# A change to a kernel

A Trainium2 kernel in raw Bass. Each change is traced through the code before it is run; then its result is given, and at the end why.

## The inputs

From the reference program:

~~~python
D_MODEL = 1024
BATCH = 1
SEQ = 256
DEPTH = 2
HEAD_DIM = 64
D_RNN = D_MODEL // 2
H_RNN = D_RNN // HEAD_DIM
RNN_BLOCK = D_RNN // H_RNN
CONV_W = 4
RG_C = 8.0
H_FOX = (D_MODEL // 2) // HEAD_DIM
FOX_W = H_FOX * HEAD_DIM
H_SB = D_MODEL // HEAD_DIM
SB_W = H_SB * HEAD_DIM
D_FF = 11 * D_MODEL // 4
Q_BLOCK = 128
RMS_EPS = 1e-6
N_EVEN = (DEPTH + 1) // 2
N_ODD = DEPTH // 2
HY_IN = 2 * D_RNN + 3 * FOX_W + H_FOX
HY_MIX = D_RNN + FOX_W
GRID_W = 64
CTX_LEN = 256
A_HEADS = 8
A_KV_HEADS = 2
A_WINDOW = 128
A_BLOCK = 128
B_HEADS = 8
NA_ROWS = 8
NA_COLS = 16
QA_W = A_HEADS * HEAD_DIM
KVA_W = A_KV_HEADS * HEAD_DIM
QKVB_W = B_HEADS * HEAD_DIM
EVEN_SPLITS = (QA_W, QA_W + KVA_W, QA_W + 2 * KVA_W, QA_W + 2 * KVA_W + QKVB_W, QA_W + 2 * KVA_W + 2 * QKVB_W)
EVEN_IN = QA_W + 2 * KVA_W + 3 * QKVB_W
EVEN_OUT = (A_HEADS + B_HEADS) * HEAD_DIM
C_HEADS = 16
C_Q_RANK = 384
C_KV_RANK = 256
C_NOPE = 64
C_ROPE = 32
C_V = 64
C_IN = C_Q_RANK + C_KV_RANK + C_ROPE
def setup_inputs(seed=0):
    out = dict(first_inputs(seed))
    for name, value in second_inputs(seed + 1).items():
        if name != "x":
            out[name + "_2"] = value
    return out
def setup_inputs(seed=0):
    import zlib
    import numpy as np
    out = dict(_drawn_inputs(seed))
    spreads = {}
    factors = {'rg_conv_b': 2.921,
     'rg_gate_b': 8.0,
     'fox_qk_norm': 4.707,
     'norm_mix_2': 8.0,
     'a_q_norm_2': 8.0,
     'a_k_norm_2': 8.0,
     'a_sink_2': 8.0,
     'b_q_norm_2': 8.0,
     'b_k_norm_2': 8.0,
     'b_rpb_2': 8.0,
     'o_qa_norm_2': 8.0,
     'o_kva_norm_2': 7.807,
     'o_qn_nope_2': 8.0,
     'o_qn_rope_2': 8.0,
     'o_kn_nope_2': 8.0,
     'o_kn_rope_2': 8.0}
    for name, (base, spread) in spreads.items():
        noise = np.random.default_rng([zlib.crc32(name.encode()), seed]).standard_normal(out[name].shape)
        drawn = base * np.exp(spread * noise) if base else spread * noise
        out[name] = jnp.asarray(drawn.astype(out[name].dtype))
    for name, factor in factors.items():
        out[name] = (out[name] * factor).astype(out[name].dtype)
    return out
~~~

## The kernel

This version passes the check below. Parts that the changes do not touch are left out, as marked.

~~~python
from contextlib import ExitStack
import numpy as np
import concourse.bass as bass
from concourse import mybir
ALU = mybir.AluOpType
ACT = mybir.ActivationFunctionType
F32 = mybir.dt.float32
F32R = mybir.dt.float32r
AX_X = mybir.AxisListType.X
P = 128
D = 1024
DC = D // P
T = 256
TJ = 2 * T
# ... lines 15 to 17 left out
FH = FC // 2
# ... lines 19 to 22 left out
SLOT = 16 * P
MQ, MR = 96, 32
GRID = 64
NA_COLS = 16
# ... lines 27 to 45 left out
def build(nc, ap):
    with ExitStack() as ctx:
        def sb(name, shape, dt=F32):
            return ctx.enter_context(nc.sbuf_tensor(name, shape, dt))
        def sem(name):
            return ctx.enter_context(nc.semaphore(name))
        x = sb("x_res", [P, DC, TJ])
        hh = sb("h_hi", [P, DC, TJ], F32R)
        hl = sb("h_lo", [P, DC, TJ], F32R)
# ... lines 55 to 57 left out
        scr = sb("scratch", [P, 4096])
        small = sb("small", [P, 64])
        vecs = sb("vecs", [P, NV])
        base_c = sb("base_c", [P, 2 * P + 2])
        mods = sb("mods", [P, 96, 2])
        gmod = sb("gmod", [P, 6, DC])
# ... lines 64 to 66 left out
        n_sq = n_blk[:, 0:TJ].rearrange("p (a b) -> p a b", a=2)
        n_acc, n_root, n_inv, n_add = (n_blk[:, k * T:(k + 1) * T] for k in range(2, 6))
# ... lines 69 to 79 left out
        psum = ctx.enter_context(nc.psum_tensor("psum", [P, 8, 512], F32))
        ident, mean_w, ada_sel = base_c[:, 0:P], base_c[:, P:2 * P], base_c[:, 2 * P:2 * P + 2]
# ... lines 82 to 103 left out
        mlp_r, mlp_g = cs3(512), cs3(512)
# ... lines 105 to 130 left out
        e_sq = n_blk[:, 0:2 * TJ].rearrange("p (a b) -> p a b", a=2)
        e_row = n_blk[:, 2 * TJ:3 * TJ]
# ... lines 133 to 145 left out
        cos_m, sin_m, rot_m, l_mean, l_eps = cd(T), cd(T), cd(P), cd(2), cd(2)
# ... lines 147 to 152 stand in the diff
        vecs_loaded = sem("vecs_loaded")
        lat_loaded = [sem(f"lat_loaded{i}") for i in range(4)]
        ctx_loaded = sem("ctx_loaded")
        x_new = sem("x_new")
# ... lines 157 to 171 left out
        ada_in = sem("ada_in")
        hi_ready = sem("hi_ready")
        lo_ready = sem("lo_ready")
        gemm_done = sem("gemm_done")
        bank_free = sem("bank_free")
# ... lines 177 to 180 left out
        h_ready = sem("h_ready")
# ... lines 182 to 196 left out
        e_bias_ready, e_roped = sem("e_bias_ready"), sem("e_roped")
# ... lines 198 to 211 stand in the diff
        def pick(t, i, cols):
            if isinstance(i, int):
# ... lines 214 to 221 left out
            def n(self, name, by=0):
                self.k[name] = self.k.get(name, 0) + by
                return self.k[name]
# ... lines 225 to 242 left out
        def even_steps():
# ... lines 244 to 252 left out
            for c in range(8):
                for t in range(2):
                    steps.append(dict(kind="l", c=c, base=0, L=TJ, jobs=[(m, t, 0) for m in range(2)], group=16 + c,
                                      first=t == 0, last=t == 1))
# ... lines 257 to 259 left out
        def even_order():
# ... lines 261 to 268 stand in the diff
                    yield "root", 0
# ... lines 270 to 361 left out
        lat_first = {("cq", 0), ("cq", 2), ("kv", 1), ("qr", 0), ("qn", 0), ("k", 0), ("qn", 2), ("v", 0)}
# ... lines 363 to 392 left out
                def body(i, base=p, first=first, load=load):
                    for j in range(2):
                        load(2 * i + first + j, (base + j) % 2)
# ... lines 396 to 433 left out
        def _(act):
# ... lines 435 to 442 left out
            def hi_next(rel, i, per_iter, e, w, between=None):
                base = pos.p + rel + 1
                if not isinstance(i, int) or base + per_iter * i <= LAST_PANEL:
                    hi(base % 2, base // 2 + i * (per_iter // 2) + 1, e, w, between)
            def square(c):
                n = pos.n("sqn", 1)
                wait(act, n_acc_done, 8 * ((n - 1) // 8) + c - 1)
                nc.scalar.activation(n_sq[:, c % 2, :], x[:, c, 0:T], ACT.Square).then_inc(n_sq_made, 1)
# ... lines 451 to 456 stand in the diff
                square(c + 1)
# ... lines 458 to 464 stand in the diff
                        leads = lead if isinstance(i, int) and i == 0 and j == 0 else None
# ... lines 466 to 472 stand in the diff
                    loop(act, n - 1, body, peel)
                    body(n - 1, True)
# ... lines 475 to 479 left out
            def swiglu(i, j):
# ... lines 481 to 483 left out
                act.wait_ge(bank_free, pos.u + 2 * i + j + 3)
                nc.scalar.activation(flat(gh, (2 * i + j) * T, T), ffn_g[:, j, :], ACT.Copy).then_inc(g_hi_done, 1)
            def ffn(f, lead):
                stage(11, 2, 1, 2, swiglu, peel=1, lead=lead)
# ... lines 488 to 496 stand in the diff
# ... lines 497 to 499 left out
            def norm(n):
                ask(ACT.Sqrt, row_t[:, 0:n], row_t[:, 0:n])
            def softmax_jobs(jobs):
                base = pos.n("jobs")
                for k in range(len(jobs) + 2):
                    if k < len(jobs):
                        j, job = base + k, jobs[k]
                        L = job["L"]
# ... lines 508 to 516 left out
                    if k >= 2:
                        j, job = base + k - 2, jobs[k - 2]
                        L = job["L"]
# ... lines 520 to 554 left out
            def even():
# ... lines 556 to 562 stand in the diff
                        unit_of[k] = pos.u
                        pos.u += 1
                        pos.e += 1
                    elif what == "sum":
                        act.wait_ge(bank_free, unit_of[k + (k >= 5)] + 3)
                        wait(act, e_sq_used, sums - 1)
                        nc.scalar.activation(e_sq[:, sums % 2, :], e_qk[:, k, :], ACT.Square).then_inc(e_sq_made, 1)
                        sums += 1
                    elif what == "root":
                        rows = (10, 16)[k]
                        act.wait_ge(e_sq_used, (5, 13)[k])
                        nc.scalar.activation(e_row[0:rows, :], psum[0:rows, 7, :], ACT.Sqrt,
                                             bias=small[0:rows, 40:41]).then_inc(e_rooted, 1)
# ... lines 576 to 580 left out
                    elif what == "out":
# ... lines 582 to 594 stand in the diff
                            n = LAT_SQ[what, k]
                            w = T if what == "cq" else TJ
                            act.wait_ge(gemm_done, pos.e + 1)
                            act.wait_ge(e_sq_used, EVEN_SQ + n - 2)
                            nc.scalar.activation(e_sq[:, n % 2, 0:w], psum[:, pos.u % 2, 0:w],
                                                 ACT.Square).then_inc(l_sq_made, 1)
# ... lines 601 to 611 left out
                    elif what == "root":
# ... lines 613 to 620 left out
                        else:
                            act.wait_ge(e_sq_used, EVEN_SQ + LAT_SQ["qn", 3])
                            nc.scalar.activation(l_row[0:32, :], psum[0:32, 6, 0:T], ACT.Sqrt,
                                                 bias=l_eps[0:32, 0:1]).then_inc(e_rooted, 1)
# ... lines 625 to 629 left out
                    elif what == "out":
# ... lines 631 to 638 stand in the diff
                square(c)
# ... lines 640 to 642 left out
            for f in range(4):
# ... lines 644 to 668 left out
                elif f == 2:
                    for what, k in stick_order():
# ... lines 671 to 674 left out
                        elif what == "out":
                            stage(1, 1, 4, 4)
                        else:
# ... lines 678 to 693 stand in the diff
            pos = Pos()
# ... lines 695 to 700 left out
            def step(ins):
                after(do(ins))
# ... lines 703 to 708 left out
            def lo_next(rel, i, per_iter, w=SLOT):
                base = pos.p + rel + 1
                lo(base % 2, base + per_iter * i, w)
# ... lines 712 to 716 left out
            def stage(n, per_iter, ev, units, evac, peel=0, last=False, w=SLOT):
                def body(i, last_turn=False):
                    for j in range(per_iter):
                        at_end = last_turn and j == per_iter - 1
                        if not (at_end and last):
                            lo_next(j, i, per_iter, SLOT if at_end else w)
                        evac(i, j)
                if last or w < SLOT:
                    loop(dve, n - 1, body, peel)
                    body(n - 1, True)
                else:
                    loop(dve, n, body, peel)
                pos.p += n * per_iter
                pos.e += ev * n * per_iter
                pos.u += units * n
# ... lines 732 to 791 left out
            def inverse_norm():
                dve.wait_ge(n_rooted, pos.n("root", 1))
                V.reciprocal(n_inv, n_root).then_inc(n_inv_done, 1)
                dve.wait_ge(n_inv_done, pos.n("root"))
            def inverse_columns():
                dve.wait_ge(n_turned, pos.n("turned", 1))
                step(V.tensor_copy(small[:, 16:18].unsqueeze(2),
                                   psum[:, 7, T:T + 16].rearrange("p (a b) -> p a b", a=2)[:, :, 0:1]))
# ... lines 800 to 805 stand in the diff
                        c = q // 2
                        dve.wait_ge(gemm_done, pos.e + q + 1)
                        V.scalar_tensor_tensor(n_add, psum[:, (pos.u + c) % 2, 0:T], 0.25, n_inv, ALU.mult,
                                               ALU.mult).then_inc(bank_free, 1)
                        freed(pos.u + c)
                        V.tensor_tensor(x[:, c, 0:T], x[:, c, 0:T], n_add, ALU.add).then_inc(x_new, 1)
                        dve.wait_ge(x_new, pos.n("xn", 1))
                        if gain:
# ... lines 814 to 821 stand in the diff
# ... lines 822 to 824 left out
            def pair_out(k, u, gain):
                xs = x[:, 2 * k:2 * k + 2, 0:T]
                V.tensor_tensor(xs, psum[:, u % 2, :].rearrange("p (a b) -> p a b", a=2), xs, ALU.add).then_inc(bank_free, 1)
# ... lines 828 to 867 left out
            def norm(parts, factor, halves):
                n = parts[0].shape[1]
                squares(parts)
                root(P, n, factor)
                for cols, gain, shift, c0 in halves:
                    for c in range(0, len(parts), 2):
                        some = range(c, min(c + 2, len(parts)))
                        tmps = [tmp_buf[:, (pos.n("tmp", 1) - 1) % 4, :] for k in some]
                        ks = [do(V.scalar_tensor_tensor(t, parts[k][:, cols], gain(k), row_t[:, cols],
                                                        ALU.mult, ALU.mult)) for k, t in zip(some, tmps)]
                        for k, kk, t in zip(some, ks, tmps):
                            after(kk)
                            split(c0 + k, cols, t, shift(k) if shift else None)
                dve.wait_ge(h_ready, pos.n("h"))
# ... lines 882 to 943 left out
            def evac_copies(copies, e, by=None):
                dve.wait_ge(gemm_done, e)
                for n, (dst, src) in enumerate(copies):
                    ins = V.tensor_copy(dst, src) if by is None else V.tensor_tensor(dst, src, by, ALU.mult)
                    if n == len(copies) - 1:
                        ins.then_inc(bank_free, 1)
                freed(pos.u)
                pos.u += 1
                pos.e += 1
# ... lines 953 to 1125 left out
            def mod(layer, what, c, who):
                return mods[:, 48 * layer + 8 * what + c, who:who + 1]
            def derive(layer, which, name, who, slot):
# ... lines 1129 to 1141 stand in the diff
                for who in range(2 if joint else 1):
                    cols = slice(T * who, T * who + T)
# ... lines 1144 to 1198 left out
            def even():
# ... lines 1200 to 1204 left out
                def place(n):
                    b = n % 2
                    if n <= 4:
                        return lambda s: (e_qk[:, n, :], psum[:, s, :])
                    if n == 5:
                        return lambda s: (a_v[:, :, :], psum[:, s, :].rearrange("p (a b) -> p a b", a=4))
                    if n <= 13:
                        return lambda s: (e_qk[:, n - 1, :], psum[:, s, :])
# ... lines 1213 to 1220 stand in the diff
                    elif what == "b":
# ... lines 1222 to 1244 left out
                    elif what == "out":
# ... lines 1246 to 1257 stand in the diff
                V.tensor_copy(flat(gh, dst, 512), mlp_g[:]).then_inc(ffn_seq, 1)
                dve.wait_ge(ffn_seq, fs + 2)
# ... lines 1260 to 1266 stand in the diff
                        k = 4 * i + 2 * j + m
                        relu2((pos.u + m) % 2, pos.e + k + 1, pos.u + k, k * 512, fb + 2 * k, gb + k + 1)
                stage(4, 2, 2, 4, evac)
                pos.n("fseq", 32)
# ... lines 1271 to 1284 stand in the diff
                    if j % 2:
                        k = 2 * i + j // 2
                        bank = (pos.u + j // 2) % 2
# ... lines 1288 to 1293 left out
                        V.scalar_tensor_tensor(xs, psum[:, bank, 0:T], g, xs, ALU.mult, ALU.add).then_inc(bank_free, 1)
                        freed(pos.u + k)
                stage(4, 4, 1, 2, evac_out, last=True)
# ... lines 1297 to 1302 stand in the diff
                    freed(pos.u)
                    pos.u += 1
                    pos.e += 1
                for what, k in latent_order():
# ... lines 1307 to 1352 left out
# ... lines 1353 to 1358 stand in the diff
                            xs = x[:, c, 0:T]
# ... lines 1360 to 1365 stand in the diff
            ffn(1, lambda c: vec("ffn_norm", 2 * DC + c))
# ... lines 1367 to 1383 stand in the diff
# ... lines 1384 to 1397 left out
            def bank(u):
                pe.wait_ge(bank_free, u + 1)
            def stage(n, per_iter, ev, units, work, peel=0):
                def body(i):
                    for j in range(per_iter):
                        work(i, j, panel(j, i, per_iter))
                loop(pe, n, body, peel)
                pos.p += n * per_iter
                pos.e += ev * n * per_iter
                pos.u += units * n
            def wtile(s, k, c, width):
                a = k * width + c * P
                return wh[s][:, a:a + P], wl[s][:, a:a + P]
# ... lines 1411 to 1436 left out
            def ffn(f):
# ... lines 1438 to 1451 left out
                def out_of(i, j, s):
# ... lines 1453 to 1465 left out
                    if f == 3 and j == 1:
# ... lines 1467 to 1473 stand in the diff
                wait(pe, ada_copied, k)
# ... lines 1475 to 1486 left out
            def sums(tables, n, rows, last_rows=None):
                u = pos.n("su", 1)
                wait(pe, small_free, u - 6)
                out = psum[0:rows, 2 + (u - 1) % 6, 0:n]
                for k, t in enumerate(tables):
                    q = pos.n("sq", 1)
                    pe.wait_ge(sq_ready, q)
                    ins = mm(out, t, sq_buf[0:t.shape[0], (q - 1) % 2, 0:n], start=k == 0, stop=k == len(tables) - 1)
                    ins.then_inc(sq_used, 1)
                pe.wait_ge(sq_used, pos.n("sq"))
                pe.sem_inc(small_done, 1)
            def small_out():
# ... lines 1499 to 1507 stand in the diff
                for c, (m, w) in enumerate(parts):
# ... lines 1509 to 1539 left out
            def unit():
                bank(pos.u)
                b = pos.u % 2
                pos.u += 1
                pos.e += 1
                return psum[:, b, :]
            def take():
                s = panel(0, 0, 1)
                pos.p += 1
                return s
# ... lines 1550 to 1643 left out
            def stick():
                u0 = pos.u
                for what, k in stick_order():
# ... lines 1647 to 1665 left out
                            ins.then_inc(gemm_done, 1)
# ... lines 1667 to 1672 stand in the diff
                            [(*wtile(s, k, m, 2 * P), hh[:, k, :], hl[:, k, :]) for k in range(DC)]
                            ).then_inc(gemm_done, 1)
# ... lines 1675 to 1728 left out
            def step_slot(k, first, end):
# ... lines 1730 to 1732 left out
                    step_turn(k - 1)
# ... lines 1734 to 1743 stand in the diff
                            out = unit()
# ... lines 1745 to 1793 left out
                    elif what == "out":
# ... lines 1795 to 1800 left out
                        for kk in range(4):
                            if k == 8:
                                pe.wait_ge(st_y, 8 + 2 * kk + 2)
                            w_hi, w_lo = wtile(s, kk, k % 4, TJ)
                            mm(out, w_hi, y_hi[:, kk, :], start=kk == 0, stop=False)
# ... lines 1806 to 1813 stand in the diff
                    product(psum[:, (pos.u + j) % 2, :],
# ... lines 1815 to 1827 stand in the diff
# ... lines 1828 to 1830 left out
                    for k in range(16):
                        a, g0 = k * P, (half * 16 + k) * T
                        first, last = half == 0 and k == 0, half == 1 and k == 15
                        mm(out, wh[s][:, a:a + P], g_both[:, :, g0:g0 + T], start=first, stop=False)
                        ins = mm(out[:, 0:T], wl[s][:, a:a + P], gh[:, g0:g0 + T], start=False, stop=last)
# ... lines 1836 to 1850 stand in the diff
                        if (what, k) == ("qr", 0):
                            pe.wait_ge(bank_free, pos.u + 2)
# ... lines 1853 to 1950 left out
# ... lines 1951 to 1965 stand in the diff
# ... lines 1966 to 1983 left out
        ins = []
# ... lines 1985 to 1987 left out
        outs = []
# ... lines 1989 to 2040 left out
    two = lambda a: np.concatenate([a, a])[:, None]
# ... lines 2042 to 2097 left out
    who = np.zeros((P, 2), np.float32)
# ... lines 2099 to 2119 left out
    for first, n in ((0, 5), (5, 8)):
# ... lines 2121 to 2123 left out
    cq = np.arange(GRID)
    c0 = np.clip(cq - NA_COLS // 2, 0, GRID - NA_COLS)
# ... lines 2126 to 2160 left out
~~~

## The check

Each version is built for the chip and then run in the instruction-level simulator with its race detector on. The run must end, and the outputs must be finite and agree with the reference within bounds. A version can fail by a data race, a semaphore race, a deadlock, NaN or inf, wrong values, a read of memory that it has not written, or a refusal by the build. The simulator fills memory that was never written with NaN and refuses most reads of bytes that still belong to an earlier tile.

## Change 1, to the kernel above

~~~diff
--- before.py
+++ after.py
@@ -147,6 +147,26 @@
         NCM = cd.n
         cq_of = lambda t, c: t[:, c * T:(c + 1) * T]
         kv_of = lambda t, c: t[:, 3 * T + c * TJ:3 * T + (c + 1) * TJ]
+        b_diag = scr[:, 2560:3072].rearrange("p (a b) -> p a b", a=4)
+        b_t = scr[:, 3072:4096].rearrange("p (a b) -> p a b", a=4)
+        NORMS = [dict(layer=0, which=0, name="norm_mix", cols=slice(T, TJ), slot=0, adds=7, r_bank=6,
+                      items=[(c, 1) for c in range(DC)],
+                      sq=[scr[:, 1792 + T * n:1792 + T * n + T] for n in range(2)], acc=scr[:, 2304:2304 + T]),
+                 dict(layer=0, which=0, name="norm_mix", cols=slice(0, T), slot=0, adds=7, r_bank=6,
+                      items=[(c, 0) for c in range(DC)], sq=[n_sq[:, n, :] for n in range(2)], acc=n_acc),
+                 dict(layer=0, which=1, name="norm_mlp", cols=slice(0, TJ), slot=2, adds=7, r_bank=6,
+                      items=[(c, w) for c in range(DC) for w in range(2)], sq=[e_sq[:, n, :] for n in range(2)], acc=e_row),
+                 dict(layer=1, which=0, name="norm_mix", cols=slice(0, TJ), slot=4, adds=7, r_bank=3,
+                      items=[(c, w) for w in range(2) for c in range(DC)], sq=[e_sq[:, n, :] for n in range(2)], acc=e_row),
+                 dict(layer=1, which=1, name="norm_mlp", cols=slice(0, T), slot=0, adds=6, r_bank=6,
+                      items=[(c, 0) for c in range(DC)], sq=[e_sq[:, n, 0:T] for n in range(2)], acc=e_row[:, 0:T])]
+        for n, job in enumerate(NORMS):
+            job["tiles"] = (job["cols"].stop - job["cols"].start) // P
+            job["bank"] = 6 - job["tiles"]
+            job["n_acc"] = sum(j["adds"] for j in NORMS[0:n])
+            job["n_item"] = sum(len(j["items"]) for j in NORMS[0:n])
+            job["n_diag"] = sum(j["tiles"] for j in NORMS[0:n])
+        who_cols = lambda w: slice(T * w, T * w + T)
         def vec(name, i=0, rows=P):
             return vecs[0:rows, VOFF[name] + i:VOFF[name] + i + 1]
         base_loaded = sem("base_loaded")
@@ -198,14 +218,18 @@
         st_scored, st_shifted, st_exp = sem("st_scored"), sem("st_shifted"), sem("st_exp")
         st_prob, st_turned, st_turn_in = sem("st_prob"), sem("st_turned"), sem("st_turn_in")
         st_out, st_y = sem("st_out"), sem("st_y")
+        b_sq_made, b_acc_done, b_summed, b_rooted = sem("b_sq_made"), sem("b_acc_done"), sem("b_summed"), sem("b_rooted")
+        b_diag_made, b_spread, b_t_made, b_hi_made = (sem("b_diag_made"), sem("b_spread"), sem("b_t_made"),
+                                                      sem("b_hi_made"))
+        hl_ready, hc_ready = sem("hl_ready"), sem("hc_ready")
         stored = sem("stored")
         def wait(eng, s, v):
             if isinstance(v, int) and v <= 0:
                 return
             eng.wait_ge(s, v)
         def loop(eng, n, body, peel):
-            if peel:
-                body(0)
+            for i in range(int(peel)):
+                body(i)
             if n > peel:
                 with eng.Fori(int(peel), n) as i:
                     body(i)
@@ -261,8 +285,10 @@
             def unit(n):
                 yield "a", n
                 yield "b", n
+            yield "first", 0
             for n in range(8):
-                yield from unit(n)
+                if n > 1:
+                    yield from unit(n)
                 if n in (1, 2, 3, 4, 5, 7):
                     yield "sum", n - 1 if n < 6 else n - 2
                 if n == 5:
@@ -451,6 +477,9 @@
             def square_one(c):
                 act.wait_ge(x_new, pos.n("xn", 1))
                 square(c)
+            def lat_square(c):
+                act.wait_ge(x_new, pos.n("xn", 1))
+                b_square(1, c)
             def square_pair(c, u):
                 act.wait_ge(bank_free, u + 3)
                 square(c)
@@ -458,7 +487,25 @@
             def square_root():
                 act.wait_ge(n_summed, pos.n("root", 1))
                 nc.scalar.activation(n_root, psum[:, 7, 0:T], ACT.Sqrt, bias=small[:, 40:41]).then_inc(n_rooted, 1)
-            def stage(n, per_iter, ev, units, extra=None, peel=0, last=False, w=SLOT, lead=None):
+            def b_square(n, c):
+                job = NORMS[n]
+                wait(act, b_acc_done, job["n_acc"] + min(c - 1, job["adds"]))
+                nc.scalar.activation(job["sq"][c % 2], x[:, c, job["cols"]], ACT.Square).then_inc(b_sq_made, 1)
+            def b_root(n):
+                job = NORMS[n]
+                act.wait_ge(b_summed, n + 1)
+                nc.scalar.activation(small[:, 16:16 + job["tiles"]].unsqueeze(2),
+                                     psum[:, job["bank"]:job["bank"] + job["tiles"], 0:1], ACT.Sqrt,
+                                     bias=small[:, 40:41]).then_inc(b_rooted, 1)
+            def b_hi(n, items):
+                job = NORMS[n]
+                for i in items:
+                    (c, w), g = job["items"][i], job["n_item"] + i
+                    col = 48 * job["layer"] + 24 * job["which"] + c
+                    act.wait_ge(b_t_made, g + 1)
+                    nc.scalar.activation(hh[:, c, who_cols(w)], b_t[:, g % 4, :], ACT.Identity,
+                                         bias=mods[:, col, w:w + 1]).then_inc(b_hi_made, 1)
+            def stage(n, per_iter, ev, units, extra=None, peel=0, last=False, w=SLOT, lead=None, then=None):
                 def body(i, last_turn=False):
                     for j in range(per_iter):
                         at_end = last_turn and j == per_iter - 1
@@ -466,7 +513,7 @@
                         if not (at_end and last):
                             hi_next(j, i, per_iter, pos.e + ev * (per_iter * i + j), SLOT if at_end else w, leads)
                         if leads:
-                            square_root()
+                            (then or square_root)()
                         if extra:
                             extra(i, j)
                 if last or w < SLOT:
@@ -488,9 +535,18 @@
                 pos.n("unit", 22)
                 for q in range(16):
                     between = None
-                    if f < 3 and q % 2 == 0 and q:
-                        between = lambda c=q // 2 - 1: square_one(c)
+                    if q % 2 == 0 and q:
+                        between = lambda c=q // 2 - 1: square_one(c) if f < 3 else lat_square(c)
                     hi_next(q, 0, 1, pos.e + q, SLOT if q == 15 else FH * P, between)
+                    if f == 3 and q < 4:
+                        if q == 0:
+                            act.wait_ge(ctx_loaded, 16)
+                        b_square(0, 2 * q)
+                        b_square(0, 2 * q + 1)
+                    if f == 3 and q == 4:
+                        b_root(0)
+                    if f == 3 and 7 <= q <= 14:
+                        b_hi(0, (q - 7,))
                 pos.p += 16
                 pos.e += 16
                 pos.u += 8
@@ -556,7 +612,15 @@
                 sums = 0
                 unit_of = {}
                 for what, k in even_order():
-                    if what == "a":
+                    if what == "first":
+                        lat_square(7)
+                        hi_next(0, 0, 1, pos.e, SLOT, lambda: b_root(1))
+                        b_hi(1, range(DC))
+                        pos.p += 1
+                        unit_of[0], unit_of[1] = pos.u, pos.u + 1
+                        pos.u += 2
+                        pos.e += 2
+                    elif what == "a":
                         if k % 2 == 0:
                             hi_next(0, 0, 1, pos.e, SLOT)
                             pos.p += 1
@@ -582,13 +646,24 @@
                         if k % 4 == 0:
                             hi_next(0, 0, 1, pos.e, SLOT)
                             pos.p += 1
+                        if k == 8:
+                            nc.scalar.preload_act_table_set("sqrt_and_others")
+                        if k > 8:
+                            act.wait_ge(bank_free, pos.u + 2)
+                            b_square(2, k - 9)
                         pos.u += 1
                         pos.e += 1
+                act.wait_ge(bank_free, pos.u + 2)
+                b_square(2, 7)
             def latent():
                 unit_of = {}
                 for what, k in latent_order():
                     if what in ("cq", "kv", "kr", "qr", "qn", "k", "v"):
-                        if (what, k) in lat_first:
+                        if (what, k) == ("cq", 0):
+                            hi_next(0, 0, 1, pos.e, SLOT, lambda: b_root(3))
+                            b_hi(3, range(2 * DC))
+                            pos.p += 1
+                        elif (what, k) in lat_first:
                             hi_next(0, 0, 1, pos.e, SLOT)
                             pos.p += 1
                         if what in ("cq", "kv"):
@@ -631,8 +706,17 @@
                         if k % 2 == 0:
                             hi_next(0, 0, 1, pos.e, SLOT)
                             pos.p += 1
+                        if k == 4:
+                            nc.scalar.preload_act_table_set("sqrt_and_others")
+                        if k > 4:
+                            act.wait_ge(bank_free, pos.u + 2)
+                            b_square(4, 2 * (k - 5))
+                            b_square(4, 2 * (k - 5) + 1)
                         pos.u += 1
                         pos.e += 1
+                act.wait_ge(bank_free, pos.u + 2)
+                b_square(4, 6)
+                b_square(4, 7)
             hi(0, 1, 0, SLOT)
             for c in range(DC - 1):
                 act.wait_ge(lat_loaded[c // 2], 16)
@@ -678,16 +762,20 @@
                             stick_pair(k)
                     for m in range(3):
                         square_pair(2 * m, pos.u - 4 + m)
-            norm(TJ)
             even()
-            norm(TJ)
-            for _ in range(2):
-                stage(4, 2, 2, 4)
-                stage(4, 2, 1, 2)
-            norm(TJ)
+            def final_square(i, j):
+                c = 2 * i + j
+                if c:
+                    act.wait_ge(bank_free, pos.u + c + 2)
+                    b_square(3, c - 1)
+            stage(4, 2, 2, 4, peel=1, lead=lambda: b_root(2), then=lambda: b_hi(2, range(2 * DC)))
+            stage(4, 2, 1, 2)
+            stage(4, 2, 2, 4)
+            stage(4, 2, 1, 2, extra=final_square, peel=4)
+            act.wait_ge(bank_free, pos.u + 2)
+            b_square(3, 7)
             latent()
-            norm(T)
-            stage(8, 2, 1, 2)
+            stage(8, 2, 1, 2, peel=1, lead=lambda: b_root(4), then=lambda: b_hi(4, range(DC)))
             stage(4, 4, 1, 2, last=True)
         @block.vector
         def _(dve):
@@ -800,6 +888,13 @@
             def ffn_out(f, gain):
                 for q in range(16):
                     lo_next(q, 0, 1, SLOT if q == 15 else FH * P)
+                    if f == 3 and q == 0:
+                        dve.wait_ge(ada_in, 24)
+                        b_gains(0)
+                    if f == 3 and q < 4:
+                        b_add(0, 2 * q)
+                        if q < 3:
+                            b_add(0, 2 * q + 1)
                     if f == 3 and q % 4 == 1:
                         ada_copy(44 + q // 4)
                     if q % 2:
@@ -814,8 +909,17 @@
                             prepare(c, gain(c))
                             if c:
                                 accumulate(c - 1)
+                        elif c:
+                            b_add(1, c - 1)
                     if f == 3 and q % 4 == 3:
                         ada_evac(44 + q // 4)
+                    if f == 3 and q == 5:
+                        b_inverse(0)
+                    if f == 3 and q >= 7:
+                        if q < 15:
+                            b_scale(0, q - 7)
+                        if q > 7:
+                            b_low(0, q - 8)
                 if gain:
                     accumulate(7)
                     prepared()
@@ -1129,13 +1233,49 @@
                 c0 = 48 * layer + 8 * (1 + 3 * which)
                 g = vecs[:, VOFF[name] + 8 * layer:VOFF[name] + 8 * layer + 8]
                 step(V.scalar_tensor_tensor(gmod[:, slot, :], mods[:, c0:c0 + 8, who], 1.0, g, ALU.add, ALU.mult))
-            def mod_norm(layer, which, whos):
-                name = ("norm_mix", "norm_mlp")[which]
-                for who in whos:
-                    derive(layer, which, name, who, who)
-                norm([x[:, c, 0:T * len(whos)] for c in range(DC)], 1.0,
-                     [(slice(T * who, T * who + T), lambda c, who=who: gmod[:, who, c:c + 1],
-                       lambda c, who=who: mod(layer, 3 * which, c, who), 0) for who in whos])
+            def b_gains(n):
+                job = NORMS[n]
+                for w in range(2):
+                    derive(job["layer"], job["which"], job["name"], w, job["slot"] + w)
+            def b_add(n, c):
+                job = NORMS[n]
+                dve.wait_ge(b_sq_made, 8 * n + c + 1)
+                if c == 0:
+                    ins = V.tensor_copy(job["acc"], job["sq"][0])
+                else:
+                    ins = V.tensor_tensor(job["acc"], job["acc"], job["sq"][c % 2], ALU.add)
+                ins.then_inc(b_acc_done, 1)
+                dve.wait_ge(b_acc_done, job["n_acc"] + c + 1)
+            def b_inverse(n):
+                job = NORMS[n]
+                r = small[:, 16:16 + job["tiles"]]
+                dve.wait_ge(b_rooted, n + 1)
+                step(V.reciprocal(r, r))
+                for t in range(job["tiles"]):
+                    V.tensor_scalar(b_diag[:, t, :], ident, r[:, t:t + 1], float(D), ALU.mult,
+                                    ALU.mult).then_inc(b_diag_made, 1)
+            def b_scale(n, i):
+                job = NORMS[n]
+                (c, w), g = job["items"][i], job["n_item"] + i
+                dve.wait_ge(b_spread, n + 1)
+                V.scalar_tensor_tensor(b_t[:, g % 4, :], x[:, c, who_cols(w)], gmod[:, job["slot"] + w, c:c + 1],
+                                       psum[:, job["r_bank"], who_cols(w)], ALU.mult, ALU.mult).then_inc(b_t_made, 1)
+            def b_low(n, i):
+                job = NORMS[n]
+                (c, w), g = job["items"][i], job["n_item"] + i
+                dve.wait_ge(b_hi_made, g + 1)
+                V.scalar_tensor_tensor(hl[:, c, who_cols(w)], b_t[:, g % 4, :],
+                                       mod(job["layer"], 3 * job["which"], c, w), hh[:, c, who_cols(w)].bitcast(F32),
+                                       ALU.add, ALU.subtract).then_inc(hc_ready if w else hl_ready, 1)
+            def b_apply(n):
+                count = len(NORMS[n]["items"])
+                for i in range(0, count + 2, 2):
+                    for k in (i, i + 1):
+                        if k < count:
+                            b_scale(n, k)
+                    for k in (i - 2, i - 1):
+                        if k >= 0:
+                            b_low(n, k)
             def gated_unit(c, bank, e, u, layer, what, joint):
                 dve.wait_ge(gemm_done, e)
                 m = 48 * layer + 8 * what + c
@@ -1213,8 +1353,16 @@
                     k = (n - 14) // 2
                     return lambda s: (b_v[:, 2 * b:2 * b + 2, k * T:(k + 1) * T],
                                       psum[:, s, :].rearrange("p (a b) -> p a b", a=2))
+                b_inverse(1)
+                b_apply(1)
                 for what, k in even_order():
-                    if what == "a":
+                    if what == "first":
+                        lo_next(0, 0, 1)
+                        pos.p += 1
+                        for n in range(2):
+                            evac_copies([place(n)(pos.u % 2)], pos.e + 1)
+                        b_gains(2)
+                    elif what == "a":
                         if k % 2 == 0:
                             lo_next(0, 0, 1)
                             pos.p += 1
@@ -1246,12 +1394,18 @@
                         if k % 4 == 0:
                             lo_next(0, 0, 1)
                             pos.p += 1
+                        if k >= 10:
+                            b_add(2, k - 10)
                         gated_unit(k % 8, pos.u % 2, pos.e + 1, pos.u, 0, 2, True)
                         pos.u += 1
                         pos.e += 1
-            def relu2(bank, e, u, dst, fs, gn):
+                b_add(2, 6)
+            def relu2(bank, e, u, dst, fs, gn, two=False):
                 dve.wait_ge(gemm_done, e)
-                V.tensor_scalar(mlp_r[:], psum[:, bank, :], 0.0, None, ALU.max).then_inc(bank_free, 1)
+                r, ps = mlp_r[:], psum[:, bank, :]
+                if two:
+                    r, ps = r.rearrange("p (a b) -> p a b", a=2), psum[:, bank:bank + 3:2, 0:T]
+                V.tensor_scalar(r, ps, 0.0, None, ALU.max).then_inc(bank_free, 1)
                 freed(u)
                 V.tensor_tensor(mlp_g[:], mlp_r[:], mlp_r[:], ALU.mult).then_inc(ffn_seq, 1)
                 dve.wait_ge(ffn_seq, fs + 1)
@@ -1260,7 +1414,7 @@
                 V.tensor_tensor(flat(gl, dst, 512), mlp_g[:], flat(gh, dst, 512).bitcast(F32),
                                 ALU.subtract).then_inc(g_ready, 1)
                 dve.wait_ge(g_ready, gn)
-            def mlp_joint():
+            def mlp_joint(final):
                 fb, gb = pos.n("fseq"), pos.n("g")
                 def evac(i, j):
                     for m in range(2):
@@ -1271,14 +1425,21 @@
                 pos.n("g", 16)
                 def evac_out(i, j):
                     k = 2 * i + j
+                    if final and k == 0:
+                        b_gains(3)
+                    if final and k > 1:
+                        b_add(3, k - 2)
                     gated_unit(k, (pos.u + j) % 2, pos.e + k + 1, pos.u + k, 0, 5, True)
-                stage(4, 2, 1, 2, evac_out)
+                stage(4, 2, 1, 2, evac_out, peel=4 if final else 0)
+                if final:
+                    b_add(3, 6)
             def mlp_latent():
                 fb, gb = pos.n("fseq"), pos.n("g")
                 def evac(i, j):
                     k = 2 * i + j
-                    relu2((pos.u + j) % 2, pos.e + k + 1, pos.u + k, k * 512, fb + 2 * k, gb + k + 1)
-                stage(8, 2, 1, 2, evac)
+                    relu2((pos.u + j) % 2, pos.e + k + 1, pos.u + k, k * 512, fb + 2 * k, gb + k + 1,
+                          isinstance(i, int) and i == 0 and j == 0)
+                stage(8, 2, 1, 2, evac, peel=1)
                 pos.n("fseq", 32)
                 pos.n("g", 16)
                 def evac_out(i, j):
@@ -1297,6 +1458,9 @@
             def latent():
                 step(V.tensor_scalar(st_small[:, 58:60], vecs[:, VOFF["qn"]:VOFF["qn"] + 2], MQ ** -0.5, None, ALU.mult))
                 gains = {"qn": st_small[:, 58:59], "qr": st_small[:, 59:60], "k": vec("kn", 0), "kr": vec("kn", 1)}
+                b_inverse(3)
+                b_apply(3)
+                b_gains(4)
                 dve.wait_ge(phase_loaded[3], 16)
                 def taken(ins):
                     ins.then_inc(bank_free, 1)
@@ -1353,6 +1517,9 @@
                     elif what == "slot":
                         step_slot(k, N_EVEN_STEPS, N_LAT)
                     elif what == "out":
+                        if k > 5:
+                            b_add(4, 2 * (k - 6))
+                            b_add(4, 2 * (k - 6) + 1)
                         dve.wait_ge(gemm_done, pos.e + 1)
                         for m in range(2):
                             c = 2 * (k % 4) + m
@@ -1360,6 +1527,8 @@
                             ins = V.scalar_tensor_tensor(xs, psum[:, bank, T * m:T * m + T], mods[:, 64 + c, 0:1], xs,
                                                          ALU.mult, ALU.add)
                         taken(ins)
+                b_add(4, 4)
+                b_add(4, 5)
             lf_big = scr[:, 0:1024].rearrange("p (a b) -> p a b", a=4)
             ffn(0, lambda c: vec("mix_norm", c))
             hybrid()
@@ -1367,17 +1536,15 @@
             ffn(2, lambda c: vec("mix_norm", DC + c))
             stick()
             ffn(3, None)
-            dve.wait_ge(ctx_loaded, 16)
-            dve.wait_ge(bank_free, pos.u + 2)
             dve.wait_ge(ada_in, ADA_PANELS)
-            mod_norm(0, 0, (0, 1))
             even()
-            mod_norm(0, 1, (0, 1))
-            mlp_joint()
-            mlp_joint()
-            mod_norm(1, 0, (0, 1))
+            b_inverse(2)
+            b_apply(2)
+            mlp_joint(False)
+            mlp_joint(True)
             latent()
-            mod_norm(1, 1, (0,))
+            b_inverse(4)
+            b_apply(4)
             mlp_latent()
         @block.tensor
         def _(pe):
@@ -1467,7 +1634,11 @@
                         ada(44 + i)
                     if f == 3 and j == 3:
                         ada_sum(44 + i)
-                stage(4, 4, 1, 2, out_of, peel=1)
+                    if f == 3 and (i, j) == (1, 0):
+                        b_sums(0)
+                    if f == 3 and (i, j) == (1, 2):
+                        b_broadcast(0)
+                stage(4, 4, 1, 2, out_of, peel=4 if f == 3 else 1)
                 pe.wait_ge(ada_in, ab + 11 + (4 if f == 3 else 0))
             def ada(k):
                 pe.wait_ge(ada_loaded, 16 * k + 16)
@@ -1499,9 +1670,30 @@
                 u = pos.n("su", 1)
                 wait(pe, small_free, u - 6)
                 return 2 + (u - 1) % 6
-            def norm(n, chunks=DC, halves=1):
-                sums([mean_w] * chunks, n, P)
-                pos.n("h", chunks * halves)
+            def b_sums(n):
+                job = NORMS[n]
+                pe.wait_ge(b_acc_done, job["n_acc"] + job["adds"])
+                for t in range(job["tiles"]):
+                    mm(psum[:, job["bank"] + t, 0:2], job["acc"][:, t * P:(t + 1) * P], mean_w[:, 0:2], start=True, stop=False)
+                for c in range(job["adds"], DC):
+                    pe.wait_ge(b_sq_made, 8 * n + c + 1)
+                    for t in range(job["tiles"]):
+                        ins = mm(psum[:, job["bank"] + t, 0:2], job["sq"][c % 2][:, t * P:(t + 1) * P], mean_w[:, 0:2],
+                                 start=False, stop=c == DC - 1)
+                ins.then_inc(b_summed, 1)
+            def b_broadcast(n):
+                job = NORMS[n]
+                c0 = job["cols"].start
+                for t in range(job["tiles"]):
+                    pe.wait_ge(b_diag_made, job["n_diag"] + t + 1)
+                    ins = mm(psum[:, job["r_bank"], c0 + t * P:c0 + (t + 1) * P], mean_w, b_diag[:, t, :], start=True,
+                             stop=True)
+                ins.then_inc(b_spread, 1)
+            def three(out, s, k, m, cols):
+                w_hi, w_lo = wtile(s, k, m, 2 * P)
+                mm(out, w_hi, hh[:, k, cols], start=k == 0, stop=False)
+                mm(out, w_hi, hl[:, k, cols], start=False, stop=False)
+                return mm(out, w_lo, hh[:, k, cols], start=False, stop=k == DC - 1)
             def head_norms(parts, rows, n, sel, bsel):
                 sums([sel(c) for c in range(len(parts))], n, rows)
                 told()
@@ -1667,6 +1859,17 @@
                     else:
                         stick_pair(k, u0)
             def joint_chunks(i, j, s, per_iter):
+                if isinstance(i, int) and i == 0 and j == 0:
+                    for m in range(2):
+                        bank(pos.u + m)
+                    for k in range(DC):
+                        pe.wait_ge(hl_ready, DC + k + 1)
+                        pe.wait_ge(hc_ready, DC + k + 1)
+                        for m in range(2):
+                            ins = three(psum[:, (pos.u + m) % 2, :], s, k, m, slice(0, TJ))
+                            if k == DC - 1:
+                                ins.then_inc(gemm_done, 1)
+                    return
                 for m in range(2):
                     bank(pos.u + 2 * per_iter * i + 2 * j + m)
                     product(psum[:, (pos.u + m) % 2, :],
@@ -1734,10 +1937,25 @@
                 if first + 2 <= k <= end + 1:
                     step_out(k - 2)
             def even():
-                pe.wait_ge(h_ready, pos.n("h"))
                 rope_after = {}
                 for what, k in even_order():
-                    if what in "ab":
+                    if what == "first":
+                        s = take()
+                        outs = [unit(), unit()]
+                        pe.wait_ge(hc_ready, DC)
+                        for m in range(2):
+                            if m == 1:
+                                b_sums(1)
+                            for kk in range(DC):
+                                three(outs[m][:, T:TJ], s, kk, m, who_cols(1))
+                        b_broadcast(1)
+                        for kk in range(DC):
+                            pe.wait_ge(hl_ready, kk + 1)
+                            for m in range(2):
+                                ins = three(outs[m][:, 0:T], s, kk, m, who_cols(0))
+                                if kk == DC - 1:
+                                    ins.then_inc(gemm_done, 1)
+                    elif what in "ab":
                         if what == "a":
                             if k % 2 == 0:
                                 s = take()
@@ -1806,8 +2024,8 @@
                             mm(out, w_hi, y_lo[:, kk, :], start=False, stop=False)
                             ins = mm(out, w_lo, y_hi[:, kk, :], start=False, stop=kk == 3)
                         ins.then_inc(gemm_done, 1)
-            def mlp_joint():
-                stage(4, 2, 2, 4, lambda i, j, s: joint_chunks(i, j, s, 2))
+            def mlp_joint(first):
+                stage(4, 2, 2, 4, lambda i, j, s: joint_chunks(i, j, s, 2), peel=int(first))
                 pe.wait_ge(g_ready, pos.n("g", 16))
                 def out_of(i, j, s):
                     bank(pos.u + 2 * i + j)
@@ -1815,13 +2033,19 @@
                             [(wh[s][:, k * P:(k + 1) * P], wl[s][:, k * P:(k + 1) * P],
                               gh[:, k * TJ:(k + 1) * TJ], gl[:, k * TJ:(k + 1) * TJ]) for k in range(16)]
                             ).then_inc(gemm_done, 1)
-                stage(4, 2, 1, 2, out_of)
+                stage(4, 2, 1, 2, out_of, peel=0 if first else 4)
             def mlp_latent():
-                pe.wait_ge(h_ready, pos.n("h"))
                 def into(i, j, s):
                     bank(pos.u + 2 * i + j)
+                    if isinstance(i, int) and i == 0 and j == 0:
+                        for k in range(DC):
+                            pe.wait_ge(hl_ready, 3 * DC + k + 1)
+                            for m in range(2):
+                                ins = three(psum[:, pos.u % 2 + 2 * m, 0:T], s, k, m, who_cols(0))
+                        ins.then_inc(gemm_done, 1)
+                        return
                     two_chunks(psum[:, (pos.u + j) % 2, :], s).then_inc(gemm_done, 1)
-                stage(8, 2, 1, 2, into)
+                stage(8, 2, 1, 2, into, peel=1)
                 pe.wait_ge(g_ready, pos.n("g", 16))
                 def out_of(i, j, s):
                     half = j % 2
@@ -1836,15 +2060,33 @@
                     ins.then_inc(gemm_done, 1)
                 stage(4, 4, 1, 2, out_of)
             def latent():
-                pe.wait_ge(h_ready, pos.n("h"))
                 pe.wait_ge(phase_loaded[3], 16)
+                b_sums(3)
+                b_broadcast(3)
                 spread_of, unit_of_v = {}, {}
                 for what, k in latent_order():
                     if (what, k) in lat_first or what == "out" and k % 2 == 0:
                         s = take()
                     if what in ("cq", "kv", "kr"):
                         m = {"cq": k % 2, "kv": 1 - k, "kr": 1}[what]
+                        if (what, k) == ("cq", 1):
+                            continue
+                        if (what, k) == ("cq", 0):
+                            outs = [unit(), unit()]
+                            for kk in range(DC):
+                                pe.wait_ge(hl_ready, 2 * DC + kk + 1)
+                                for m in range(2):
+                                    ins = three(outs[m][:, 0:T], s, kk, m, who_cols(0))
+                                    if kk == DC - 1:
+                                        ins.then_inc(gemm_done, 1)
+                            continue
                         out, w = unit(), T if what == "cq" else TJ
+                        if (what, k) == ("kv", 0):
+                            for kk in range(DC):
+                                pe.wait_ge(hc_ready, 2 * DC + kk + 1)
+                                ins = three(out, s, kk, m, slice(0, TJ))
+                            ins.then_inc(gemm_done, 1)
+                            continue
                         product(out[:, 0:w], [(*wtile(s, kk, m, 2 * P), hh[:, kk, 0:w], hl[:, kk, 0:w])
                                               for kk in range(DC)]).then_inc(gemm_done, 1)
                     elif what in ("qr", "qn"):
@@ -1951,15 +2193,14 @@
             ffn(2)
             stick()
             ffn(3)
-            norm(TJ, halves=2)
             even()
-            norm(TJ, halves=2)
-            pe.wait_ge(h_ready, pos.n("h"))
-            mlp_joint()
-            mlp_joint()
-            norm(TJ, halves=2)
+            b_sums(2)
+            b_broadcast(2)
+            mlp_joint(True)
+            mlp_joint(False)
             latent()
-            norm(T)
+            b_sums(4)
+            b_broadcast(4)
             mlp_latent()
 _EVENTS = {"ffn_in0": 1, "ffn_out0": 1, "hy_in": 1, "hy_out": 1, "ffn_in1": 1, "ffn_out1": 1, "ffn_in2": 1,
            "ffn_out2": 1, "sb_in": 1, "sb_out": 4, "ffn_in3": 1, "ffn_out3": 1, "e_in": 4, "e_out": 4}
~~~

### Trace

1. Hunks in order.
- Views: `b_diag` = scr 2560:3072, `b_t` = scr 3072:4096, table `NORMS` (squares, accumulator, PSUM banks, semaphore bases).
- Ten new semaphores (`b_sq_made`, `b_acc_done`, `b_summed`, `b_rooted`, `b_diag_made`, `b_spread`, `b_t_made`, `b_hi_made`, `hl_ready`, `hc_ready`); `loop` peels several trips; `even_order` begins with "first".
- ACT: `lat_square`, `b_square`, `b_root`, `b_hi`, `then=` in `stage`, squares in `ffn`, `even`, `latent` and the last joint MLP.
- DVE: `b_gains`, `b_add`, `b_inverse`, `b_scale`, `b_low`, `b_apply` replace `mod_norm`; `relu2` gains a two-bank form.
- PE: `b_sums`, `b_broadcast`, `three`; first panels are gated on `hl_ready`/`hc_ready`, and waits on `h_ready` go.

2. `NORMS` bases. The adds are 7, 7, 7, 7, 6, so `n_acc` = 0, 7, 14, 21, 28. The items are 8, 8, 16, 16, 8, so `n_item` = 0, 8, 16, 32, 48. The tiles are 2, 2, 4, 4, 2, so `bank` = 4, 4, 2, 2, 4 and `n_diag` = 0, 2, 4, 8, 12. No sums bank passes 5. Job 3 broadcasts into bank 3, one of its own sums banks, but `b_root(3)` has read it before `b_diag` exists. That closes through `b_rooted` and `b_diag_made`.

3. `loop` with several peels: `for i in range(int(peel)): body(i)`, then `if n > peel`. With n=4 and peel=4 no dynamic loop remains, which gives trips 0, 1, 2, 3. With peel False nothing is peeled. Closed.

4. Arithmetic of the new norm. `b_sums` puts acc^T times `mean_w[:, 0:2]` in a bank per tile, ACT takes the root, DVE inverts and scales ident by D, and `mean_w` times the diagonal spreads it. For a mean_w of 1/D the factors cancel. The value of mean_w is on a line left out. Each tile's sum has its own bank, so `start=True` clears no other open group. The broadcasts share a bank but each is a complete group, and the Trainium skill's PSUM page says that the flag clears bits and not data.

5. Job 0 and job 1 in `ffn(3)`, the ACT side. Per q the order is `hi_next(..., between)`, then for q < 4 `b_square(0, 2*q)` and `b_square(0, 2*q + 1)`.
- q=0: between is None; squares (0,0), (0,1). Made: 2.
- q=1: between is None; squares (0,2), (0,3). The waits are `b_acc_done` 1 and 2. Made: 4.
- q=2: `if q % 2 == 0 and q` holds, so between is `lat_square(0)`, which calls `b_square(1, 0)` inside `hi_next`, ahead of (0,4) and (0,5).

6. What does `b_square(1, 0)` wait for? The line is `wait(act, b_acc_done, job["n_acc"] + min(c - 1, job["adds"]))` with n_acc = 7, c = 0 and min(-1, 7) = -1, so the value is 6. `wait` skips only values at or below 0, so ACT waits for `b_acc_done` >= 6. Before it, `act.wait_ge(x_new, ...)` wants the update of x chunk 0.

7. What can DVE supply? In `ffn_out`, for q < 4 comes `b_add(0, 2*q)` and for q < 3 also `b_add(0, 2*q + 1)`, each starting with `dve.wait_ge(b_sq_made, 8 * n + c + 1)`.
- q=0: adds 0 and 1 wait for made 1 and 2. `b_acc_done` = 2.
- q=1: adds 2 and 3 wait for made 3 and 4. `b_acc_done` = 4. Then x chunk 0 is updated and `x_new` increments, so ACT's first wait of q=2 passes.
- q=2: `b_add(0, 4)` waits for `b_sq_made` >= 5. Made stands at 4.
The fifth increment belongs to ACT's next square, which is `b_square(1, 0)` itself, and that is held at `b_acc_done` >= 6. The counter is at 4, and only DVE's `b_add` increments it.

8. Can anything break the cycle? `b_acc_done` is incremented only in `b_add` by DVE. `b_sq_made` is incremented only in `b_square` by ACT. The Trainium skill's PSUM page calls the ScalarE and VectorE queues strict FIFO, so squares (0,4) and (0,5) cannot overtake the held one. Could `hi_next` skip `between`? It passes it to `hi` while base is at most `LAST_PANEL`, and `ffn(3)` is followed by all the later panels. The body of `hi` is left out, but `square_one` for f < 3 goes through the same argument and is what feeds the earlier norms. If `between` ran at either end of `hi`, it would still precede the two squares of that turn. PE's `b_sums(0)` waits for `b_acc_done` 7 at (1,0), so it gives no help.

9. Were the wait absent, would the counts be sound? The fifth increment would come from the square of job 1, chunk 0, and `b_add(0, 4)` would take it for job 0's chunk 4 in scr 1792:2048. The shared counter assumes that all eight squares of job 0 come first, which the ACT order breaks at q=2. The fault is thus in the interleaving, and the wait turns it into a stop.

10. Remaining places, briefly. The diagonal tiles of `b_inverse(1)` are rewritten after `b_rooted` 2, which follows `b_summed` 2, which PE issues after `b_broadcast(0)`; matmuls complete in order. `b_t` has four slots: in `b_apply`, scale i+4 comes after `b_low` i on DVE, and that one waited for `b_hi_made`, so ACT's read of the slot is over. In the first turn of `mlp_latent` PE fills banks b and b+2, columns 0:T, and `relu2` reads `bank:bank+3:2`, the same two. For job 2, `b_square(2, 0)` follows ACT's root wait for `e_sq_used` 13, so PE has finished with `e_sq`.

11. Could something fail before q=2 of `ffn(3)`? Job 0's squares and accumulator lie in scr 1792:2560, and other users of scr there are on lines left out. The context half of x is awaited by `act.wait_ge(ctx_loaded, 16)` before the first square. The new operands, fp32 reads of PSUM by ACT and DVE, are legal under the PSUM page. Nothing printed fails earlier.

12. Forecast. The certain fault, on every schedule, is the cycle of steps 5 to 8: ACT holds at `b_acc_done` >= 6 with the counter at 4, and DVE holds at `b_sq_made` >= 5 with the counter at 4. The run should hang in the output phase of the fourth feed-forward. A race in scratch space or a build refusal is only possible, on unseen lines.

Verdict before the run: it deadlocks (chance of passing: 4 in 100).

### Result

The version deadlocked.

~~~text
DeadlockException: Deadlock detected!
simulate(): machine quiescent with 46 timeline(s) still parked — deadlock:
  core 0 I-11536: parked on SemWait { wait: SyncWait { sync_type: semaphore, id: 129, ant_name: Some("lo_ready"), wait_mode: sem_ge_imm, wait_value: Some(340), wait_reg: None }, receive_overhead_ns: 29 }
  core 0 I-115
~~~

## Trying a fix

Steps 5 to 8 found this cycle: ACT waits for `b_acc_done` 6 and DVE's next add needs `b_sq_made` 5, both at 4. The printed wait for `lo_ready` 340 is likely downstream; the message is cut there. The repair must put job 0's eight squares before job 1's first.

~~~diff
--- before.py
+++ after.py
@@ -536,5 +536,5 @@
                 for q in range(16):
                     between = None
-                    if q % 2 == 0 and q:
+                    if q % 2 == 0 and q > (2 if f == 3 else 0):
                         between = lambda c=q // 2 - 1: square_one(c) if f < 3 else lat_square(c)
                     hi_next(q, 0, 1, pos.e + q, SLOT if q == 15 else FH * P, between)
@@ -544,4 +544,6 @@
                         b_square(0, 2 * q)
                         b_square(0, 2 * q + 1)
+                    if f == 3 and q == 3:
+                        lat_square(0)
                     if f == 3 and q == 4:
                         b_root(0)
~~~

ACT now makes job 0's squares 0 to 7 by q=3, then job 1's chunk 0. DVE's order is the same: seven adds of job 0, then `b_add(1, 0)` late in q=3, which needs `b_sq_made` 9. That square needs only `x_new` from q=1 and `b_acc_done` 6, so no new cycle closes. Counts and bases stay. The remaining risk is a later fault that the stop hid, such as a scratch or bank overlap on unseen lines. Chance of passing: 72 in 100.

The patched version failed with a data race.

~~~text
RaceCondition: Single-core race (core 0)
WRITE(scratch) without proper synchronization with prior op READ(scratch) which is DVE instruction #1413, but this WRITE is only synchronized with DVE instructions through #1410.
Prior Instruction I-5354 : DVE TensorScalarPtr wait:S[b_hi_made]>=9 out=[dt.float32r@h_lo_set:[[4096, 128], [1, 256]]] in=[dt.float32@scratch_set+3072:[[4096, 128], [1, 256]], dt.float32@mods_set:[[192, 128], [1, 1]], dt.float32@h_hi_set:[[4096, 128], [1, 256]]] op0=AluOpType.add reverse0=False op1=AluOpType.subtract reverse1=False apply_transpose=False is_tensor_scalar_addr=False is_scalar_tensor_tensor=True is_tensor_tensor_scan=False negate_second_output=False  update:S[hl_ready]++1
[cut]
~~~

### A second try, on top of the first

The first fault is gone: the run reached job 1's `b_low`, and a race that the stop hid now shows. The message names the prior read, DVE #1413 with `b_hi_made` >= 9, which is `b_low(1, 0)` reading `b_t` slot 0 at 3072; the writer is cut. In `b_apply(1)` DVE issues scales 0 to 3, lows 0 and 1, then scale 4. Item 4 is g = 12, slot 0 again, so the writer is likely `b_scale(1, 4)`. Counting back from #1413, scale 1 is #1410. Low 1's wait for `b_hi_made` 10 reaches DVE back through `b_t_made` 10, hence exactly through #1410. Step 10 took program order on DVE as enough. A scale must come behind a wait or an explicit drain that covers the low four items earlier, here a wait through that low's own counter, in every job.

~~~diff
--- before.py
+++ after.py
@@ -1261,4 +1261,8 @@
                 (c, w), g = job["items"][i], job["n_item"] + i
                 dve.wait_ge(b_spread, n + 1)
+                if i >= 4:
+                    side = job["items"][i - 4][1]
+                    past = [v for j in NORMS[0:n] for _, v in j["items"]] + [v for _, v in job["items"][0:i - 3]]
+                    dve.wait_ge(hc_ready if side else hl_ready, past.count(side))
                 V.scalar_tensor_tensor(b_t[:, g % 4, :], x[:, c, who_cols(w)], gmod[:, job["slot"] + w, c:c + 1],
                                        psum[:, job["r_bank"], who_cols(w)], ALU.mult, ALU.mult).then_inc(b_t_made, 1)
~~~

Item i - 4's low is always issued before scale i, in `b_apply` and in `ffn_out`, so the wait cannot deadlock. Its counts are 1 to 4 for jobs 0 and 1, start at 9 for job 2 and 17 for job 3, and are 25 to 28 for job 4; only `b_low` increments either counter. The first four scales of a job follow the waited reciprocal of `b_inverse`. The later jobs have not yet been run, so another hidden overlap is the main risk. Chance of passing: 70 in 100.

The patched version passed the check.

The run confirms both cures together; the second patch was not tested alone, and nothing was run on a chip. The message cut off the writer, so that it is `b_scale(1, 4)` rests on the count back from #1413 and on this run, in which only waits before scales were added. The wait orders each slot's rewrite after DVE's own read, so it cures the race and gives up only overlap between a scale and the low four items back. "in every job" is too wide: in job 0 the `x_new` waits of `ffn_out` already lie between that low and the scale, so there it is redundant.

## Why change 1 failed

A shared counter names a job's squares only while every earlier job's squares are issued first; this follows from the code's counts, plus the PSUM page's strict FIFO for ScalarE and VectorE. Before the change `mod_norm` ran after `ffn(3)`, so no second norm was mixed into it. A chip would hang too, since the counts alone close the cycle.

The runs showed a second rule, which is the race detector's: a DVE write to a slot must be ordered after DVE's own earlier read of it, and program order is not enough. A wait for another engine's answer covers only what that answer was ordered after. In the old `norm`, `after(kk)` waited for each pair of products, which DVE issues after the pair before has been split, so a slot of the ring of four came round with such a wait in between. `b_apply` had no such wait.

The trace in hindsight. The forecast of a deadlock was right. Steps 5 to 7 decided it, and their counts hold. The claim in steps 7 and 12 that DVE holds at its `b_sq_made` wait rests on the left-out bodies of `hi` and `lo`; `lo_next` precedes the add, so DVE may park there instead, with the same deadlock. Step 10 closed the `b_t` slots on ACT's read and on DVE's program order. The first try's run shows that this was too little: DVE's own read in `b_low` also needed a wait before the slot was rewritten, and the hang had hidden that. The value of `mean_w` in step 4 stays unprinted.

To carry over. When two jobs share a counting semaphore and one job's instructions are interleaved with the other's on an in-order queue, count both sides' increments at the first turn where they mix, including waits computed from a base minus one. For a ring of slots, check every reader before a rewrite, the writing engine's own reads included.
